# A change to a kernel

A Trainium2 kernel in raw Bass. Each change is traced through the code before it is run; then its result is given, and at the end why.

## The inputs

From the reference program:

~~~python
D_MODEL = 1024
BATCH = 1
SEQ = 256
DEPTH = 2
N_EVEN = (DEPTH + 1) // 2
N_ODD = DEPTH // 2
NORM_EPS = 1e-6
F32 = jnp.float32
GLA_HEADS = 4
GLA_DK = D_MODEL // 16
GLA_DV = D_MODEL // 8
GLA_RANK = 16
GLA_TAU = 16.0
GLA_CHUNK = 64
GLA_SIZES = (GLA_HEADS * GLA_DK, GLA_HEADS * GLA_DK, GLA_HEADS * GLA_DV, GLA_HEADS * GLA_DV, GLA_RANK)
GLA_COLS = 2 * GLA_HEADS * GLA_DK + 2 * GLA_HEADS * GLA_DV + GLA_RANK
RWKV_HEADS = 8
RWKV_N = 64
RWKV_WIDTH = RWKV_HEADS * RWKV_N
RWKV_LORA_W = 64
RWKV_LORA_A = 64
RWKV_LORA_G = 128
RWKV_CHUNK = 16
RWKV_DECAY_SCALE = 0.6065306597126334
RWKV_GN_EPS = RWKV_N * 1e-5
RWKV_L2_EPS = 1e-12
RWKV_SIZES = (RWKV_WIDTH, RWKV_LORA_W, RWKV_WIDTH, RWKV_WIDTH, RWKV_LORA_A, RWKV_LORA_G)
RWKV_COLS = 3 * RWKV_WIDTH + RWKV_LORA_W + RWKV_LORA_A + RWKV_LORA_G
AB_COLS = GLA_COLS + RWKV_COLS
LRU_WIDTH = D_MODEL // 2
LRU_BLOCKS = 4
LRU_BLOCK = LRU_WIDTH // LRU_BLOCKS
LRU_C = 8.0
LRU_CONV = 4
MLSTM_HEADS = 4
MLSTM_CONV = 4
def setup_inputs(seed=0):
    out = dict(first_inputs(seed))
    for name, value in second_inputs(seed + 1).items():
        if name != "x":
            out[name + "_2"] = value
    return out
def setup_inputs(seed=0):
    import zlib
    import numpy as np
    out = dict(_drawn_inputs(seed))
    spreads = {}
    factors = {'mem_norm_g': 4.593,
     'rwkv_k_k': 8.0,
     'rwkv_ln_g': 2.947,
     'lru_gate_b': 8.0,
     'mlstm_norm_g': 3.288,
     'norm_xattn_g': 5.324,
     'hgrn_lb_2': 3.476,
     'hgrn_norm_w_2': 3.215,
     'g_post_ffn_2': 3.926,
     'b_gu_2': 8.0,
     'b_down_2': 8.0}
    for name, (base, spread) in spreads.items():
        noise = np.random.default_rng([zlib.crc32(name.encode()), seed]).standard_normal(out[name].shape)
        drawn = base * np.exp(spread * noise) if base else spread * noise
        out[name] = jnp.asarray(drawn.astype(out[name].dtype))
    for name, factor in factors.items():
        out[name] = (out[name] * factor).astype(out[name].dtype)
    return out
~~~

## The kernel

This version passes the check below. Parts that the changes do not touch are left out, as marked.

~~~python
from contextlib import ExitStack, nullcontext
import numpy as np
import concourse.bass as bass
from concourse import mybir
F32 = mybir.dt.float32
ALU = mybir.AluOpType
ACT = mybir.ActivationFunctionType
AX = mybir.AxisListType.X
ADD, SUB, MUL, MAX, MIN = ALU.add, ALU.subtract, ALU.mult, ALU.max, ALU.min
T = 256
D = 1024
EPS = 1e-6
# ... lines 13 to 18 left out
SLOT = 4096
DFF = 2752
FLIGHT = 4
# ... lines 22 to 82 left out
    at, off = 0, {}
# ... lines 84 to 87 left out
def pack_vectors(x):
    mu = x["rwkv_mu"][0]
    src = {
# ... lines 91 to 158 left out
LOADS = """
# ... lines 160 to 166 left out
class Marks:
    def __init__(self):
        self.at, self.final = {}, False
    def put(self, name, value):
        if self.final:
            assert self.at[name] == value, (name, self.at[name], value)
        else:
            assert name not in self.at, name
            self.at[name] = value
    def get(self, name):
        return self.at[name] if self.final else self.at.get(name)
class Lane:
    def __init__(self, kind, e, marks, sems):
        self.kind, self.e, self.m, self.sems = kind, e, marks, sems
        self.sem, self.n, self.last, self.seen = None, 0, None, {}
        self.sides, self.due = [], None
    def begin(self, stage):
        self.sem, self.n = self.sems(stage + "_" + self.kind), 0
    def ge(self, token):
        if token is not None and self.e is not None and self.seen.get(token[0].name, 0) < token[1]:
            self.e.wait_ge(token[0], token[1])
            self.seen[token[0].name] = token[1]
    def wait_ge(self, *names):
        for name in names:
            self.ge(self.m.get(name))
    def signalled(self):
        self.n += 1
        self.last = (self.sem, self.n)
# ... lines 195 to 220 left out
        at = self.m.get("due " + name)
# ... lines 222 to 233 left out
    def unit(self, name):
        k = self.m.get("slot " + name)
        self.wait_ge("load " + name)
        return self.slots[0 if k is None else k]
    def used(self, name):
        self.m.put("used " + name, self.last)
class Vec(Lane):
    def tt(self, out, a, b, op):
        self.ge(self.last)
        if self.e is not None:
            self.e.tensor_tensor(out, a, b, op).then_inc(self.sem, 1)
        self.signalled()
    def ts(self, out, a, s1, s2, op0, op1):
        self.ge(self.last)
        if self.e is not None:
            if op1 is None:
                self.e.tensor_scalar(out, a, s1, None, op0).then_inc(self.sem, 1)
            else:
                self.e.tensor_scalar(out, a, s1, s2, op0, op1).then_inc(self.sem, 1)
        self.signalled()
    def stt(self, out, a, s, b, op0, op1, accum=None):
        self.ge(self.last)
        if self.e is not None:
            self.e.scalar_tensor_tensor(out, a, s, b, op0, op1, accum_out=accum).then_inc(self.sem, 1)
        self.signalled()
    def copy(self, out, a):
        self.ge(self.last)
        if self.e is not None:
            self.e.tensor_copy(out, a).then_inc(self.sem, 1)
        self.signalled()
    def recip(self, out, a):
        self.ge(self.last)
        if self.e is not None:
            self.e.reciprocal(out, a).then_inc(self.sem, 1)
        self.signalled()
    def memset(self, out, v):
        self.ge(self.last)
        if self.e is not None:
            self.e.memset(out, v).then_inc(self.sem, 1)
        self.signalled()
    def scan(self, out, d0, d1, init, op0, op1):
        self.ge(self.last)
        if self.e is not None:
            self.e.tensor_tensor_scan(out, d0, d1, init, op0, op1).then_inc(self.sem, 1)
        self.signalled()
    def reduce(self, out, a, op):
        self.ge(self.last)
        if self.e is not None:
            self.e.tensor_reduce(out, a, AX, op).then_inc(self.sem, 1)
        self.signalled()
    def max8(self, out, a):
        self.ge(self.last)
        if self.e is not None:
            self.e.max(out, a).then_inc(self.sem, 1)
        self.signalled()
class Scal(Lane):
    def act(self, out, a, func, scale=1.0, bias=0.0, accum=None):
        self.ge(self.last)
        if self.e is not None:
            self.e.activation(out, a, func, bias=bias, scale=scale, accum_out=accum).then_inc(self.sem, 1)
        self.signalled()
    def copy(self, out, a):
        self.ge(self.last)
        if self.e is not None:
            self.e.activation(out, a, ACT.Copy).then_inc(self.sem, 1)
# ... lines 299 to 303 left out
class Tens(Lane):
    def __init__(self, kind, e, marks, sems):
        super().__init__(kind, e, marks, sems)
# ... lines 307 to 318 left out
    def mm(self, out, lhsT, rhs, start, stop, sig=None):
        self.open = sig is None
        if self.e is not None:
            r = self.e.matmul(out, lhsT, rhs, start=start, stop=stop, skip_group_check=True)
            if sig is not None:
                r.then_inc(self.sem, 1)
# ... lines 325 to 327 left out
    def tr(self, out, a, ident, sig=None):
        self.open = sig is None
        if self.e is not None:
            r = self.e.transpose(out, a, ident)
            if sig is not None:
                r.then_inc(self.sem, 1)
# ... lines 334 to 336 left out
    def unit_part(self, name, part):
# ... lines 338 to 341 left out
        self.wait_ge(f"load {name}" if part is None else f"load {name} part {part}")
        k = self.m.get("slot " + name)
        return self.slots[0 if k is None else k]
    def used(self, name):
        assert not self.open, name
        super().used(name)
# ... lines 348 to 351 left out
    def occupy(self, name, k):
        before = self.occupant.get(k)
        self.occupant[k] = name
        self.m.put("bank " + name, k)
        if before is not None:
            self.wait_ge("free " + before)
        return self.banks[k]
    def tile(self, name, bank=None, hold=False):
# ... lines 360 to 362 left out
        self.m.put("fill " + name, self.steps)
# ... lines 364 to 383 left out
    def side_done(self, name):
        self.midway = False
        self.m.put("due " + name, self.steps + 1)
# ... lines 387 to 393 left out
    def fill(self, name, n):
        self.advance(n)
        self.m.put("fill " + name, self.steps)
    def drain(self, name):
        while self.sides:
            self.advance(1)
        self.m.put("fill " + name, self.steps)
    def settle(self, name):
        while self.midway:
            self.advance(1)
        self.m.put("fill " + name, self.steps)
class Feed(Lane):
    def __init__(self, kind, e, marks, sems):
        super().__init__(kind, e, marks, sems)
        self.i, self.holds, self.counts, self.order, self.offs = 0, {}, {}, [], {}
        self.ring = list(range(NSLOT))
        self.experts, self.since = [], {}
    def take(self, name):
        lent = self.m.at.get("lent " + name, ())
        while self.holds.get(self.ring[self.i % len(self.ring)]) in lent:
            self.i += 1
        k = self.ring[self.i % len(self.ring)]
        self.i += 1
        before = self.holds.get(k)
        self.holds[k] = name
        self.m.put("slot " + name, k)
        return k, before
    def join(self, k, *marks):
        at = self.i % len(self.ring)
        self.ring, self.i = [k] + self.ring[at:] + self.ring[:at], 0
        self.since[k] = marks
    def load_parts(self, names, srcs, parts):
        n = SLOT // parts
        taken = []
        for name in names:
            k, before = self.take(name)
            self.wait_ge("used " + before)
            taken.append(k)
        for part in range(parts):
            for name, src, k in zip(names, srcs, taken):
                sem = self.sems(f"slot{k}part{part}")
                self.ge(self.order[-PART_FLIGHT])
                self.order.append((sem, 16))
                if self.e is not None:
                    at = slice(part * n, (part + 1) * n)
                    self.e.dma_start(self.slots[k][:, at], src[:, at]).then_inc(sem, 16)
                self.m.put(f"load {name}" + (f" part {part}" if part < parts - 1 else ""), (sem, 16))
    def once(self, k, name, piece, *marks):
        self.m.put("slot " + name, k)
        self.wait_ge(*marks)
        self.ge(self.order[-FLIGHT])
        sem = self.sems(f"slot{k}")
        at, rows, src = piece
        if self.e is not None:
            self.e.dma_start(self.slots[k][0:rows, at:], src).then_inc(sem, 16)
        self.order.append((sem, 16))
        self.m.put("load " + name, (sem, 16))
    def reserve(self, name):
        k, before = self.take(name)
        self.m.put("load " + name, self.m.get("used " + before))
    def load(self, name, *pieces, ordered=True):
        k, before = self.take(name)
        if before is not None:
            self.wait_ge("used " + before)
        self.wait_ge(*self.since.pop(k, ()))
        self.counts[k] = self.counts.get(k, 0) + 16 * len(pieces)
        sem = self.sems(f"slot{k}")
        if ordered:
            if len(self.order) >= FLIGHT:
                self.ge(self.order[-FLIGHT])
            self.order.append((sem, self.counts[k]))
        for at, rows, src in pieces:
            n = int(np.prod(src.shape[1:]))
# ... lines 467 to 472 stand in the diff
        self.counts[name] = n
        if self.e is not None:
            self.e.dma_start(dst, src).then_inc(sem, 16)
        self.m.put(f"load {name}{n}", (sem, n))
class Arena:
    def __init__(self, tensor, size):
        self.t, self.size, self.at = tensor, size, 0
    def reset(self, at=0):
        self.at = at
    def get(self, *shape):
# ... lines 483 to 489 left out
        kw = {c: s for c, s in zip(names[:-1], shape[:-1])}
# ... lines 491 to 499 left out
def build(nc, dram, out):
    ctx = ExitStack()
    with ctx:
# ... lines 503 to 512 left out
        RG = sb("ring", NSLOT * SLOT)
        AN = (212863 // 4) - (nconst + ncol + 10 * D + 640 + (NSLOT + 1) * SLOT) - 96
        KV_ = sb("kv", SLOT)
# ... lines 516 to 521 left out
        EXTRA = TOP - 1056 - SLOT
# ... lines 523 to 526 left out
        Lane.slots = [RG[:, i * SLOT:(i + 1) * SLOT] for i in range(NSLOT)]
        Lane.slots += [KV_[:, :], AR.t[:, EXTRA:EXTRA + SLOT]]
        Lane.slots += [AR.t[:, EXTRA - SLOT:EXTRA], AR.t[:, EXTRA - 2 * SLOT:EXTRA - SLOT]]
        Lane.slots += [ALL[:, 2 * D + TOP:], ALL[:, 0:SLOT]]
        IN_KV, IN_EXTRA, IN_MOE, IN_MOE2, IN_MIX, ONCE = 3, 4, 5, 6, 7, 8
        made = {}
        def sems(name):
            if name not in made:
                made[name] = ctx.enter_context(nc.semaphore(name))
            return made[name]
        marks = Marks()
        cst, at = {}, 0
# ... lines 539 to 541 left out
        at = sum(consts[n].shape[1] for n in list(consts)[:list(consts).index("gla")])
# ... lines 543 to 560 left out
        OMU, NEG, at = {}, {}, 16
# ... lines 562 to 585 left out
        def rstd_tok_s(S, src, n):
            for i in range(2):
                S.act(XS[:, i, :], src[:, i, :], ACT.Square, accum=SS[:, i:i + 1])
# ... lines 589 to 596 left out
        def squares_s(S, src, n, ready, gain=None):
            for b in range(4):
                if ready is not None:
                    S.wait_ge(f"{ready}{b}")
# ... lines 601 to 606 left out
        def sum_p(P, n, src=SQ, part=None, b=None):
# ... lines 608 to 627 left out
        def root_v(V, n, out=None, eps=EPS):
# ... lines 629 to 636 left out
        def scaled_v(V, dst, src, gain, n, r=None, sig="x"):
# ... lines 638 to 684 left out
        def weight_sums_v(V, unit, spare, which, after=None):
            b = corners(V.unit(unit)[:, 0:4096])
            t1, t2, t4 = spare
            if 1 in which:
                if after is not None:
                    V.wait_ge(after)
                V.tt(t1, b[0][1], b[0][0], SUB)
                V.tt(t2, b[1][1], t1, SUB)
                V.mark(f"{unit}.t2")
            if 3 in which:
                V.tt(b[0][1], b[1][1], b[0][1], SUB)
                V.mark(f"{unit}.t3")
            if 4 in which:
                V.tt(t4, t2, b[1][0], SUB)
                V.mark(f"{unit}.t4")
        def tokens_half(bank):
            return bank[:, 0:256].rearrange("p (j t) -> p j t", j=2)
        def seven_p(P, unit, n, xn, spare, k0, first):
# ... lines 703 to 725 left out
            if not first:
                P.wait_ge(f"{n}.first")
# ... lines 728 to 750 left out
        def half_rows_p(P, acc, halves, unit, n, ready):
            w = P.unit(unit)[:, D:D + 512]
            P.wait_ge(ready)
# ... lines 754 to 759 left out
        def down_p(P, blocks, unit, per, n, ready=None, merged=1, before={}, at_last={}, halves=None):
# ... lines 761 to 765 left out
            for gs in passes:
# ... lines 767 to 773 left out
                for cb in range(8):
# ... lines 775 to 781 left out
                    for q, (kk, w) in enumerate(parts):
# ... lines 783 to 788 left out
                        if ready is not None:
                            P.wait_ge(ready(kk))
# ... lines 791 to 836 left out
        def mixer0_s(S):
            S.begin("in0")
            for b in range(4):
                if b % 2 == 0:
                    S.wait_ge(f"load x{b // 2}16")
# ... lines 842 to 845 left out
            S.wait_ge("load mem16")
# ... lines 847 to 861 left out
        def mixer0_v(V):
# ... lines 863 to 868 left out
            V.wait_ge("load cols16")
            for c in range(8):
                if c % 4 == 0:
                    V.wait_ge(f"load x{c // 4}16")
# ... lines 873 to 906 left out
        def mixer0_p(P):
# ... lines 908 to 911 left out
            P.wait_ge("load small016")
# ... lines 913 to 952 left out
        def front_p(P):
# ... lines 954 to 959 left out
            P.wait_ge("free m0.b1", "load lora64")
# ... lines 961 to 970 left out
            P.wait_ge("load const16")
# ... lines 972 to 985 left out
            def heads(n, ready, src):
                for j in (0, 2):
                    b = P.tile(f"{n}{j}")
                    P.wait_ge(ready)
# ... lines 990 to 1024 left out
            for n, src, ready in (("v", VV, "free rkv.v2"), ("a", EP, "rw.ep"), ("k", KE, "rw.ke"), ("b", BE, "rw.be")):
                P.fill("rw.f" + n, FILLS[1])
                for i in range(2):
                    b = P.tile(f"rw.t{n}{i}")
                    P.wait_ge(ready)
# ... lines 1030 to 1032 left out
        def front_s(S):
# ... lines 1034 to 1117 left out
            for n, dst, ready in (("a", ADt, "rw.ep"), ("k", KEt, "free rw.b2")):
                for i in range(2):
                    b = S.tile(f"rw.t{n}{i}")
                    S.wait_ge(ready)
                    S.copy(dst[:, i, :], b)
                    S.free(f"rw.t{n}{i}")
        def front_v(V):
# ... lines 1125 to 1137 left out
            V.wait_ge("load const16", "gla.sp")
# ... lines 1139 to 1215 left out
            for n, dst, ready in (("v", Vt, "rw.kk"), ("b", BEt, "rw.ke")):
                for i in range(2):
                    b = V.tile(f"rw.t{n}{i}")
                    V.wait_ge(ready)
                    V.copy(dst[:, i, :], b)
                    V.free(f"rw.t{n}{i}")
        def front_g(G):
            G.begin("gla")
            G.wait_ge("load const16", "rw.exps", "rw.a2s", "rw.a2")
# ... lines 1225 to 1266 left out
        def rwkv_p(P):
# ... lines 1268 to 1385 left out
            down_p(P, [MIX[:, c, :] for c in range(8)], "mixo0", 4, "mixo0",
                   ready=lambda kk: "gla.mix" if kk < 4 else "rw.mix1",
                   before={1: lambda: end("m", 1), 3: lambda: end("v", 1)})
# ... lines 1389 to 1431 left out
        def rwkv_v(V):
# ... lines 1433 to 1514 left out
            first = end(0)
# ... lines 1516 to 1584 left out
        def mix1_early_v(V):
# ... lines 1586 to 1591 left out
            V.wait_ge("load gates32")
# ... lines 1593 to 1596 left out
        def mix1_p(P):
# ... lines 1598 to 1612 left out
            def gates():
                P.fill("m1.f1", 2)
                for g in range(2):
                    for j in (0, 2):
                        b = P.tile(f"lru.{g}{j}")
                        P.wait_ge("load gates16", "lru.c")
# ... lines 1619 to 1683 left out
            down_p(P, [MIX[:, c, :] for c in range(8)], "mixo1", 4, "mixo1",
                   ready=lambda kk: "lru.mix" if kk < 4 else f"ml.mix{kk // 2 * 2 - 4}")
# ... lines 1686 to 1783 left out
        def mix1_v(V):
# ... lines 1785 to 1862 left out
            def done(j):
# ... lines 1864 to 1893 left out
        def cond_s(S):
            S.wait_ge("load cond16")
# ... lines 1896 to 1905 left out
        def modulated_v(V):
            V.wait_ge("m2.ge")
# ... lines 1908 to 1923 left out
        def xattn_p(P, n):
# ... lines 1925 to 1961 left out
            down_p(P, [MIX[:, c, :] for c in range(8)], f"wo{n}", 4, f"wo{n}",
                   ready=lambda kk: f"free {x}.o{kk // 2}")
        def xattn_s(S, n):
            S.begin(f"xa{n}")
            x = f"xa{n}"
# ... lines 1967 to 1970 left out
            else:
# ... lines 1972 to 1974 left out
                S.mark("m2.ge")
# ... lines 1976 to 2002 left out
        def xattn_v(V, n):
            V.begin(f"xa{n}")
            x = f"xa{n}"
# ... lines 2006 to 2046 left out
        CB2 = [AR.get(2, 256) for _ in range(2)]
        UB = AR.get(2, 256)
        FFN = [((b - a), [(c, min(128, b - a - c)) for c in range(0, b - a, 128)]) for (a, b), _ in ffn_groups()]
        FBLOCKS, FHALF = [AC[:, k, :] for k in range(21)], AC[:, 21, :]
        UG = XS_[:, 1536:2048].rearrange("p (q t) -> p q t", q=2)
        SEVENS, LAST = 10, 10
        LATE = CB2[1]
# ... lines 2054 to 2064 stand in the diff
            P.begin(f"ffn{n}")
            f = f"f{n}"
            def halves(w, b, w2, c1, name):
                for c in range(8):
                    P.mm(b[0:64, 256:512], w[:, c, c1:c1 + 64], XT[:, c, :], c == 0, c == 7)
                    P.mm(b[64:128, 256:512], w[:, c, w2 + c1:w2 + c1 + 64], XT[:, c, :], c == 0, c == 7,
                         sig=name if c == 7 else None)
            w2, tiles = FFN[LAST]
            P.main, P.i = [2], 0
            w = P.unit(f"up{n}.{LAST}")[:, 0:16 * w2].rearrange("p (k n) -> p k n", k=8)
            names = [f"{f}.u{LAST}", f"{f}.g{LAST}"]
            for name, c0 in zip(names, (0, w2)):
# ... lines 2077 to 2083 left out
            P.used(f"up{n}.{LAST}")
            for g in range(SEVENS):
                seven_p(P, f"up{n}.{g}", f"{f}.{g}", f, SPARE[n][g % 2], first_bank(g), g == 0)
            P.main, P.i = [0, 1, 2, 3], 0
            down_p(P, FBLOCKS, f"dn{n}", 4, f"dn{n}", ready=lambda kk: f"{f}.ac{kk}", merged=2,
                   halves=FHALF)
        def ffn_s(S, n):
            S.begin(f"ffn{n}")
            f = f"f{n}"
            squares_s(S, HT, f, f"wo{n}.h", gain=coff["ffn_g"] + 8 * n)
# ... lines 2094 to 2108 left out
            def first(g):
                S.wait_ge(f"{f}.{g}.p1")
                if g:
                    S.wait_ge(f"{f}.{g - 1}.u2" if g > 1 else f"{f}.0.c11")
                S.copy(FIRST, tokens_half(S.banks[first_bank(g)]))
                S.mark(f"{f}.{g}.first")
            def copied(g):
                S.wait_ge(f"{f}.{g}.p2", f"{f}.c{g - 1}")
                S.copy(UB[:, :, 0:128], tokens_half(S.banks[first_bank(g)]))
                S.free(f"{f}.{g}a")
                S.mark(f"{f}.{g}.c11")
            first(0)
# ... lines 2121 to 2131 stand in the diff
            silu(SEVENS - 1)
            S.table(LNEXP)
            if n == 0:
                mix1_early_s(S)
        def ffn_v(V, n):
            V.begin(f"ffn{n}")
            f = f"f{n}"
# ... lines 2139 to 2147 left out
            def gated(g):
                gates = LATE if g == LAST else UG
                for q, (c1, cw) in enumerate(FFN[g][1]):
                    V.wait_ge(f"{f}.s{g}{q}")
                    cb, at = CB2[g % 2][0:cw, q, :], g * 2 + q
                    V.tt(AC[0:cw, at, :], gates[0:cw, q, :], cb, MUL)
                    if cw == 64:
# ... lines 2155 to 2162 stand in the diff
                V.tt(UB[0:64, 1, :], b[0:64, 256:512], RB[0:64], MUL)
                V.mark(f"{f}.u{LAST}.in")
                V.tt(LATE[0:64, 1, :], b[64:128, 256:512], RB[64:128], MUL)
                V.free(f"{f}.u{LAST}")
# ... lines 2167 to 2173 stand in the diff
                one, six, five, seven = (tokens_half(V.banks[first_bank(g) + k]) for k in range(4))
                if g:
                    sums(g + 1, 1)
                V.wait_ge(f"{m}.first", f"{m}.p6")
                V.tt(U2, FIRST, six, ADD)
                V.mark(f"{m}.u2")
# ... lines 2180 to 2185 stand in the diff
                V.wait_ge(f"{m}.p7")
                V.tt(U3, U2, seven, ADD)
                V.free(f"{m}c")
                if g:
                    gated(before)
                V.wait_ge(f"{m}.p5")
                V.tt(UG[:, :, 128:256], U3, five, ADD)
                V.mark(f"{m}.c22")
                if g == 0:
                    conv(before)
                    V.wait_ge(f"{m}.p2")
# ... lines 2197 to 2202 stand in the diff
                if g:
                    V.wait_ge(f"{m}.c11")
                V.tt(UB[:, :, 128:256], U3, six, SUB)
                V.free(f"{m}e")
                V.mark(f"{f}.u{g}.in")
                V.wait_ge(f"{m}.p3")
                V.tt(UG[:, :, 0:128], U2, five, ADD)
                V.free(f"{m}d")
            conv(SEVENS - 1)
            gated(SEVENS - 1)
# ... lines 2213 to 2235 left out
        SPLIT = ((0, slice(0, 128)), (1, slice(128, 384)))
        def att_p(P):
            oa = None
            for k in range(10):
# ... lines 2240 to 2254 left out
                if k >= 2:
# ... lines 2256 to 2258 left out
                    vs = slice(hd * 64, hd * 64 + 64)
# ... lines 2260 to 2267 left out
            P.m.put("due at.sq", P.steps + 1)
            yield True
            P.m.put("due at.o", P.steps + 1)
# ... lines 2271 to 2346 left out
        def mixer2_p(P):
# ... lines 2348 to 2370 left out
            def states(*cs):
                bs = []
                for c in cs:
                    bs.append(P.tile(f"hg.s{c}", bank=6 if c == 6 else None))
# ... lines 2375 to 2411 left out
            down_p(P, [MIX[:, c, :] for c in range(8)], "out2", 4, "out2",
                   ready=lambda kk: "free at.y1" if kk < 4 else "free hg.y1",
                   before={4: lambda: (turned(0), outputs(1)), 7: lambda: turned(1)},
# ... lines 2415 to 2625 left out
        counts = {}
        def moe_head_p(P):
# ... lines 2628 to 2638 left out
            P.wait_ge("load router32")
# ... lines 2640 to 2662 left out
        def biases_p(P):
            P.wait_ge("load b_down64")
# ... lines 2665 to 2711 left out
        def moe_head_v(V):
# ... lines 2713 to 2724 left out
            V.wait_ge("load router32")
# ... lines 2726 to 2742 left out
            V.wait_ge("mo.ge")
# ... lines 2744 to 2751 left out
            route_g(V, JOBS[0])
# ... lines 2753 to 2771 left out
        def sorted_v(V):
# ... lines 2773 to 2776 left out
            V.mark("mo.order")
# ... lines 2778 to 2793 left out
        def route_p(P, q, n):
# ... lines 2795 to 2802 left out
            if n != JOBS[0]:
# ... lines 2804 to 2817 left out
        def route_g(lane, n):
            width = 128 // len(GROUPS[n])
            rank, gate = (RK, GT) if n[0] == "e" else (RKP, GTP)
            parts = [(slice(g * width, (g + 1) * width), [rank[:, i, e:e + 1] for i in range(2)],
# ... lines 2822 to 2832 left out
            for i in range(2):
                lane.ts(GGM[:, i, o], cst["iota"][:, 0:o.stop - o.start], rank[i], gate[i], ALU.is_equal, MUL)
        def units_of(n, what, count):
            return [f"{n}.{what}.{g}" for g in range(count)]
        def expand_p(P, b, x, units, first, sig, ready=None):
            width = 128 // len(units)
            w = [P.unit(u).rearrange("p (k n) -> p k n", k=8) for u in units]
# ... lines 2840 to 2849 stand in the diff
            width = 128 // len(units)
            w = [P.unit(u).rearrange("p (s k n) -> p s k n", s=PARTS, k=8) for u in units]
            for c in range(8):
                for g in range(len(units)):
                    o = slice(g * width, (g + 1) * width)
                    P.mm(b[o, :], x[:, c, o], w[g][:, :, c, :], c == 0, c == 7,
                         sig=sig if (c == 7 and g == len(units) - 1) else None)
            for u in units:
                P.used(u)
        def columns(part):
            return slice(512 // PARTS * part, 512 // PARTS * (part + 1))
        def narrow_parts_p(P, n, x, units, q):
            width = 128 // len(units)
            def scattered(half, part, source):
                o = columns(part) if half else slice(0, 512)
# ... lines 2865 to 2871 left out
            for part in range(PARTS):
                last = part == PARTS - 1
                w = [P.unit_part(u, None if last else part).rearrange("p (s k n) -> p s k n", s=PARTS, k=8)
                     for u in units]
                b = P.tile(f"{n}.d1{part}")
                for c in range(8):
                    for g in range(len(units)):
                        o = slice(g * width, (g + 1) * width)
                        P.mm(b[o, 0:512 // PARTS], x[:, c, o], w[g][:, part, c, :], c == 0, c == 7,
                             sig=f"{n}.d1{part}" if (c == 7 and g == len(units) - 1) else None)
                if last:
                    for u in units:
                        P.used(u)
# ... lines 2885 to 2887 left out
        def up_biases_p(P, n, k, sel):
            b = [P.tile(f"{n}.h{k}{gl}", hold=True) for gl in range(2)]
            for gl in range(2):
                rows = slice((k * 2 + gl) * 32, (k * 2 + gl) * 32 + 32)
                P.mm(b[gl], sel[rows, :], BG[rows, :], True, False, sig=f"{n}.b{k}" if gl else None)
            return b
        def up_p(P, n, q, k, count, sel, between=None):
            ready = None
            if (n, k) == (JOBS[0], 0):
                P.wait_ge("load bg16", "mo.s0")
                b = up_biases_p(P, n, k, sel)
                route_p(P, q, n)
                ready = [f"free {n}.x{half}" for half in range(2)]
            else:
                P.wait_ge("load bg16", f"free {n}.s", f"{n}.gm", "mo.s0")
                b = up_biases_p(P, n, k, sel)
            for gl in range(2):
                if gl and between is not None:
                    between()
                expand_p(P, b[gl], xgs[q], units_of(n, f"gu{k}{gl}", count), False, f"{n}.h{k}{gl}",
                         None if gl else ready)
            P.release(f"{n}.h{k}0")
            P.release(f"{n}.h{k}1")
        def scratch_of(n, k):
            if (n, k) == (JOBS[0], 0):
                return [DEAD[:, D + h * 512:D + h * 512 + 512] for h in range(2)]
            return tmp[k]
        def up_v(V, n, k, before, between=None):
# ... lines 2916 to 2922 left out
            if before is not None:
                V.wait_ge(before)
# ... lines 2925 to 2930 left out
        def up_s(S, n, k, before):
            if before is not None:
                S.wait_ge(before)
# ... lines 2934 to 2946 left out
        def contract_p(P, n, count):
            P.wait_ge(f"free {n}.t0", f"free {n}.t1")
            for k in range(2):
                if (n, k) == (JOBS[-1], 1):
                    narrow_parts_p(P, n, ats, units_of(n, "dn1", count), (len(JOBS) - 1) % 2)
                    continue
                b = P.tile(f"{n}.d{k}")
                narrow_p(P, b, ats, units_of(n, f"dn{k}", count), f"{n}.d{k}")
        def contract_s(S, n):
            for k in range(1 if n == JOBS[-1] else 2):
# ... lines 2957 to 2968 left out
        JOBS = "e0 e1 p0 p1 q0 w0 p2 p3 p4 p5 p6 p7 p8 w1 q1".split()
        REST_AT, COUNT_AT = 2, 6
        def moe_p(P):
            P.warm("mo.w2", ident, cst["tri"], 2)
            P.main, P.i = list(range(Y_BANK)), 0
            for at, n in enumerate(JOBS):
                late, q = JOBS[at - 1] if at else None, at % 2
                sel = SELP[q]
                def first():
                    if late is not None:
                        turn_act_p(P, late, 1)
                    else:
                        gates_p(P, n)
# ... lines 2982 to 3047 left out
        def moe_g(G):
            G.begin("moe")
            G.wait_ge("mo.h3")
            for at, n in enumerate(JOBS):
                table, es = cst["id4"] if n[0] == "e" else PERM, GROUPS[n]
                if at > 1:
                    G.wait_ge("mo.pt", f"{JOBS[at - 2]}.b1")
# ... lines 3055 to 3059 left out
                G.wait_ge("mo.rkd", "mo.gt", f"{JOBS[at - 1]}.s")
# ... lines 3061 to 3065 left out
        def rounds(lane, body, again):
            lane.begin("round")
            before = dict(lane.seen)
# ... lines 3069 to 3142 left out
        def squares_of(S, k, n):
            half, o = STEPS[k]
            for i in range(2):
                if i:
                    S.wait_ge(f"{n}.y{k}1")
                elif k > 1:
# ... lines 3149 to 3151 left out
        def gained_v(V, k, n):
            half, o = STEPS[k]
            c = slice(half * 512 + o.start, half * 512 + o.stop)
            for i in (1, 0):
                if i == 0:
                    V.wait_ge(f"{n}.q{k}0")
                elif k > 1:
# ... lines 3159 to 3175 left out
        def again(lane, what):
            if lane.e is not None:
                lane.e.wait_ge(sems("s_again"), 1)
# ... lines 3179 to 3186 left out
        def again_p(P):
            if P.e is not None:
                P.e.sem_inc(sems("s_again"), 1)
# ... lines 3190 to 3194 left out
        def result_at(lane):
            k = lane.m.get(f"slot {JOBS[-1]}.dn0.0")
            return lane.slots[0 if k is None else k][:, 0:2 * D].rearrange("p (i d) -> p i d", i=2)
# ... lines 3198 to 3209 left out
        def out_f(F, n):
            for i in range(2):
                F.wait_ge(f"{n}.h{i}")
                if F.e is not None:
                    F.e.dma_start(out[i * 128:(i + 1) * 128, :], result_at(F)[:, i, :]).then_inc(sems("s_out"), 16)
        def tensor(P):
            P.begin("start")
# ... lines 3217 to 3228 left out
        def scalar(S):
            S.begin("start")
# ... lines 3231 to 3248 left out
        def vector(V):
            V.begin("start")
# ... lines 3251 to 3259 left out
            moe_head_v(V)
            moe_v(V)
            end_v(V, "end")
            rounds(V, lambda r: round_v(V, r), again_v)
        def gpsimd(G):
            G.begin("start")
# ... lines 3266 to 3273 stand in the diff
            def flat(name, parts, n):
                o = F.offs.get(name, 0)
                F.offs[name] = o + parts * n
                return dram[name][o:o + parts * n].rearrange("(p n) -> p n", p=parts)
            def block(name):
                what, _, n = name.partition(".")
# ... lines 3280 to 3282 left out
                if what in ("up0", "up1"):
                    at, size = (128 * 16 * sum(f[0] for f in FFN[k0:k1]) for k0, k1 in ((0, int(n)), (int(n), int(n) + 1)))
                    return [(0, 128, dram[what][at:at + size].rearrange("(p n) -> p n", p=128))]
                if what in ("dn0", "dn1"):
                    at = int(n) * 4 * 128 * D
                    size = 4 * D if int(n) < 5 else D + 512
                    return [(0, 128, dram[what][at:at + 128 * size].rearrange("(p n) -> p n", p=128))]
                size = 128 * 4 * D
                src = dram[what][int(n) * size:(int(n) + 1) * size]
                return [(0, 128, src.rearrange("(p n) -> p n", p=128))]
            def expert_loads(n, what, u):
                per = 4 if what == "gu" else 2
                name = f"gu{u // 2}{u % 2}" if what == "gu" else f"dn{u}"
                if n[0] == "e":
                    for g, e in enumerate(GROUPS[n]):
                        F.load(f"{n}.{name}.{g}", (0, 128, dram[what][e * per + u]))
                    return
                for g, e in enumerate(F.experts):
                    src = dram[what][bass.ds(e * per + u, 1)].rearrange("a p n -> (a p) n")
                    F.load(f"{n}.{name}.{g}", (0, 128, src), ordered=n[0] != "r")
            def chosen(c):
                return F.e.value_load(NI[0:1, c:c + 1], min_val=0, max_val=NEXP - 1) if F.e is not None else 0
            first = dram["ab_small"][0:128 * 8 * 272].rearrange("(p n) -> p n", p=128)
            F.get("x0", HT_[:, 0:1024], dram["x"][:, 0:1024])
            F.get("cols", COL[:, :], dram["cols"])
            F.get("small0", F.slots[0][:, 0:4 * 272], first[:, 0:4 * 272])
            F.get("x1", HT_[:, 1024:2048], dram["x"][:, 1024:2048])
            for name in LOADS.split():
                if name == "rw_scratch":
                    F.reserve(name)
                    continue
                if name == "wq0.0":
                    F.join(IN_EXTRA, "rw.y1")
                if name == "up1.0":
                    F.join(IN_KV, "xa1.o3")
                if name == "up0.10":
                    F.wait_ge("mixo0.a3")
                    F.get("cond", CROW, dram["cond"].partition_broadcast(128))
                    F.get("gates", GW.rearrange("p g e -> p (g e)"), dram["lru_gw"])
                    F.get("gates", QKVR, dram["ml_qkv"])
                F.load(name, *block(name))
                if name == "ab_small":
                    F.get("mem", MX_[:, :], dram["mem"])
                if name == "ab.0":
                    F.get("const", C_[:, :], dram["consts"])
                if name == "ab.2":
                    F.wait_ge("nm.ss")
                    for dst, src in (("al", "gla_al"), ("w2", "rw_w2"), ("a2", "rw_a2"), ("g2", "rw_g2")):
                        F.get("lora", LORA[dst], dram[src])
            def first_loads(u):
                for g, e in enumerate(GROUPS[JOBS[0]]):
# ... lines 3334 to 3337 left out
                    if (u, g) != (2, 1):
                        F.load(f"{JOBS[0]}.gu{u // 2}{u % 2}.{g}", (0, 128, dram["gu"][e * 4 + u]))
            def second_loads():
                e, f = GROUPS[JOBS[1]], GROUPS[JOBS[0]]
                F.join(IN_MIX, "out2.a3")
                F.load(f"{JOBS[1]}.gu00.0", (0, 128, dram["gu"][e[0] * 4]))
                F.once(ONCE, f"{JOBS[0]}.gu10.1", (0, 128, dram["gu"][f[1] * 4 + 2]), "mo.t11")
# ... lines 3345 to 3351 stand in the diff
            held = {}
            for at, n in enumerate(JOBS):
                if n[0] != "e":
                    F.wait_ge("mo.order")
                    held[n] = [chosen(16 + e) for e in GROUPS[n]]
                for k in range(2):
                    for gl in range(2):
                        F.experts = held.get(n)
                        if at == 0:
# ... lines 3361 to 3366 stand in the diff
                        F.experts = held.get(JOBS[at - 1])
                        expert_loads(JOBS[at - 1], "dne", 0)
                        expert_loads(JOBS[at - 1], "dne", 1)
            F.experts, n = held.get(JOBS[-1]), JOBS[-1]
            expert_loads(n, "dne", 0)
            F.load_parts(units_of(n, "dn1", len(GROUPS[n])),
                         [dram["dne"][bass.ds(e * 2 + 1, 1)].rearrange("a p n -> (a p) n") for e in F.experts], PARTS)
# ... lines 3374 to 3376 left out
            with ExitStack() as first:
                if F.e is not None:
                    first.enter_context(F.e.If(count > 0))
                    F.e.wait_ge(sems("s_out"), 32)
                with ExitStack() as asked:
                    for r in range(ROUNDS):
# ... lines 3383 to 3385 left out
                        for u in range(4):
                            expert_loads(f"r{r}", "gu", u)
# ... lines 3388 to 3390 left out
                if F.e is not None:
                    F.e.wait_ge(sems("s_out"), 64)
            if F.e is not None:
                F.e.wait_ge(sems("s_out"), 32)
        kinds = (("tensor", Tens, tensor), ("vector", Vec, vector), ("scalar", Scal, scalar), ("gpsimd", Vec, gpsimd),
                 ("sync", Feed, sync))
        for kind, lane, program in kinds:
            counted = lane(kind, None, marks, sems)
            program(counted)
            if kind == "tensor":
                asked = [u for u in counted.asked if u[0] != "r" and u.partition(".")[0] not in GROUPS]
                order = [u for u in LOADS.split() if u in asked]
                assert asked == order, " ".join(asked)
# ... lines 3404 to 3406 left out
        def _(e):
            sync(Feed("sync", e, marks, sems))
        @block.vector
        def _(e):
            vector(Vec("vector", e, marks, sems))
        @block.gpsimd
        def _(e):
            gpsimd(Vec("gpsimd", e, marks, sems))
        @block.scalar
        def _(e):
            scalar(Scal("scalar", e, marks, sems))
        @block.tensor
        def _(e):
            tensor(Tens("tensor", e, marks, sems))
def arrays(x):
# ... lines 3422 to 3443 left out
    for n in range(2):
# ... lines 3445 to 3448 left out
        a[f"up{n}"] = pack_cols(x["ffn_w_up"][n], ffn_groups())
        a[f"dn{n}"] = pack_rows(x["ffn_w_down"][n], 4)
    gu = x["w_gu_2"][0]
    a["gu"] = gu.reshape(NEXP, 8, 128, 2, 2, 512).transpose(0, 4, 3, 2, 1, 5).reshape(NEXP * 4, 128, 4096)
# ... lines 3453 to 3471 left out
~~~

## The check

Each version is built for the chip and then run in the instruction-level simulator with its race detector on. The run must end, and the outputs must be finite and agree with the reference within bounds. A version can fail by a data race, a semaphore race, a deadlock, NaN or inf, wrong values, a read of memory that it has not written, or a refusal by the build. The simulator fills memory that was never written with NaN and refuses most reads of bytes that still belong to an earlier tile.

## Change 1, to the kernel above

~~~diff
--- before.py
+++ after.py
@@ -467,6 +467,21 @@
             if self.e is not None:
                 self.e.dma_start(self.slots[k][0:rows, at:at + n], src).then_inc(sem, 16)
         self.m.put("load " + name, (sem, self.counts[k]))
+    def load_halves(self, names, srcs, first_half):
+        taken = [self.take(name) for name in names]
+        for h in range(2):
+            for name, src, (k, before) in zip(names, srcs, taken):
+                self.wait_ge("used " + before if h else first_half)
+                self.ge(self.order[-FLIGHT])
+                self.counts[k] += 16
+                sem = self.sems(f"slot{k}")
+                if h:
+                    self.order.append((sem, self.counts[k]))
+                if self.e is not None:
+                    at = slice(h * SLOT // 2, (h + 1) * SLOT // 2)
+                    self.e.dma_start(self.slots[k][:, at], src[:, at]).then_inc(sem, 16)
+        for name, (k, before) in zip(names, taken):
+            self.m.put("load " + name, (self.sems(f"slot{k}"), self.counts[k]))
     def get(self, name, dst, src):
         sem = self.sems("s_" + name)
         n = self.counts.get(name, 0) + 16
@@ -2054,11 +2069,6 @@
         quarter = lambda t, *at: [t[:, o:o + 1024].rearrange("p (q n) -> p q n", q=4) for o in at]
         SPARE = [[quarter(KV_, 0, 1024, 2048), quarter(AR.t, 10752, 11776, 13312)],
                  [quarter(AR.t, 8192, 9216, 10240), quarter(AR.t, 11264, 12288, 13312)]]
-        def ffn_g(G, n):
-            G.begin(f"ffn{n}")
-            G.wait_ge(f"xa{n}.o3")
-            for g in range(2):
-                weight_sums_v(G, f"up{n}.{g}", SPARE[n][g], (1, 3, 4))
         def first_bank(g):
             return 4 - 4 * (g % 2)
         def ffn_p(P, n):
@@ -2121,11 +2131,9 @@
             S.free(f"{f}.0a")
             tap(LAST)
             silu(LAST)
-            first(1)
             tap(0)
             for g in range(1, SEVENS):
-                if g > 1:
-                    first(g)
+                first(g)
                 silu(g - 1)
                 copied(g)
                 tap(g)
@@ -2155,8 +2163,8 @@
                         V.tt(AC[64:128, at, :], gates[0:cw, q, :], cb, MUL)
                     V.mark(f"{f}.ac{at}")
             def sums(g, *which):
-                if 1 < g < SEVENS:
-                    weight_sums_v(V, f"up{n}.{g}", SPARE[n][g % 2], which, f"used up{n}.{g - 2}")
+                if g < SEVENS:
+                    weight_sums_v(V, f"up{n}.{g}", SPARE[n][g % 2], which, f"used up{n}.{g - 2}" if g > 1 else None)
             def last_in():
                 b = V.got(f"{f}.u{LAST}")
                 V.tt(UB[:, 0, :], b[:, 0:256], RB, MUL)
@@ -2167,7 +2175,9 @@
                 b = V.got(f"{f}.g{LAST}")
                 V.tt(LATE[:, 0, :], b[:, 0:256], RB, MUL)
                 V.free(f"{f}.g{LAST}")
+            sums(0, 1)
             root_v(V, f)
+            sums(0, 3, 4)
             halved_v(V, f, (f"{f}.u{LAST}", f"{f}.g{LAST}"))
             for g in range(SEVENS):
                 m, before = f"{f}.{g}", g - 1 if g else LAST
@@ -2180,6 +2190,7 @@
                 V.free(f"{m}b")
                 if g == 0:
                     last_in()
+                    sums(1, 1)
                 else:
                     conv(before)
                     sums(g + 1, 3)
@@ -2197,6 +2208,7 @@
                     V.tt(UB[:, :, 0:128], FIRST, tokens_half(V.banks[3]), ADD)
                     V.free(f"{m}f")
                     V.mark(f"{m}.c11")
+                    sums(1, 3)
                     gated(before)
                 sums(g + 1, 4)
                 V.wait_ge(f"{m}.p4")
@@ -2840,10 +2852,11 @@
             for c in range(8):
                 if ready is not None and c % 4 == 0:
                     P.wait_ge(ready[c // 4])
+                done = sig if c == 7 else f"{sig} half" if ready is not None and c == 3 else None
                 for g in range(len(units)):
                     o = slice(g * width, (g + 1) * width)
                     P.mm(b[o, :], x[:, c, o], w[g][:, c, :], first and c == 0, c == 7,
-                         sig=sig if (c == 7 and g == len(units) - 1) else None)
+                         sig=done if g == len(units) - 1 else None)
             for u in units:
                 P.used(u)
         def narrow_p(P, b, x, units, sig):
@@ -3266,8 +3279,6 @@
             G.wait_ge("load const16")
             front_g(G)
             rwkv_g(G)
-            ffn_g(G, 0)
-            ffn_g(G, 1)
             moe_g(G)
             G.m.put("moe.end gpsimd", G.last)
         def sync(F):
@@ -3345,7 +3356,9 @@
                 F.wait_ge("mo.pg1")
                 for r, (_, half) in enumerate(TURNS):
                     F.get("b_down", BDOWN[32 * r:32 * r + 32, :], dram["b_down"][:, half * 512:half * 512 + 512])
-                F.load(f"{JOBS[1]}.gu00.1", (0, 128, dram["gu"][e[1] * 4]))
+                F.load_halves([f"{JOBS[1]}.gu00.1", f"{JOBS[1]}.gu01.0"],
+                              [dram["gu"][e[1] * 4], dram["gu"][e[0] * 4 + 1]], f"{JOBS[0]}.h00 half")
+                F.load(f"{JOBS[1]}.gu01.1", (0, 128, dram["gu"][e[1] * 4 + 1]))
             F.get("bg", BG, dram["b_gu"])
             F.get("router", ROUTER[:, 0:256], flat("router", 128, 256))
             F.get("router", ROUTER[:, 256:288], dram["b_router"].partition_broadcast(128))
@@ -3361,6 +3374,8 @@
                             first_loads(k * 2 + gl)
                         elif (at, k, gl) == (1, 0, 0):
                             second_loads()
+                        elif (at, k, gl) == (1, 0, 1):
+                            continue
                         else:
                             expert_loads(n, "gu", k * 2 + gl)
                     if at and k == 0:
~~~

### Trace

1. The hunks in order.
 - `load_halves` (Feed): two ring slots, each filled by two DMAs of 2048 columns, +16 each on `slot{k}`.
 - `ffn_g` deleted: GpSimd's weight sums for groups 0 and 1.
 - `ffn_s`: `first(1)` moves from before `tap(0)` to after it.
 - `sums`: guard `1 < g < SEVENS` becomes `g < SEVENS`; `after` is None for g of 0 or 1.
 - `ffn_v`: `sums(0, 1)` and `sums(0, 3, 4)` around `root_v`; `sums(1, 1)` and `sums(1, 3)` in trip 0.
 - `expand_p`: an extra signal `{sig} half` at c == 3 when `ready` is given.
 - `gpsimd`: two `ffn_g` calls removed.
 - `second_loads`: `load_halves` for `e1.gu00.1` and `e1.gu01.0`, then `e1.gu01.1`.
 - Job loop: `(1, 0, 1)` now continues.

2. Which slots does `load_halves` take? `IN_KV` = 3 is the first index after the ring slots, so NSLOT is 3. KV and EXTRA are joined in the LOADS loop; MOE and MOE2 would make 7. Those two joins are not printed (perhaps among lines 3334 to 3337). `first_loads` puts 4 x 2 - 1 = 7 units in the ring, the eighth going to ONCE. `join` sets the new slot first and the oldest next, so `e1.gu00.0` takes IN_MIX and the next two takes are the slots of `e0.gu00.0` and `e0.gu00.1`. That matches the signal chosen, `e0.h00 half`.

3. Does that signal cover the bytes overwritten? `expand_p` views a unit as `p (k n)` with k=8, n=512. Trips c = 0..3 read columns 0..2047, exactly `slice(0, SLOT // 2)`. The loop has c outside and g inside, and the signal is on g == len-1 at c == 3, so both units' first halves have been read. The Trainium skill's TensorE page states that matmuls start and complete in program order, so this increment follows every earlier read. At c = 4..7 only columns 2048..4095 are read. The second half waits for `"used " + before`, put after the c == 7 signal. The conditional parses as `("used " + before) if h else first_half`. Both halves are ordered.

4. Is the name produced? `ready` is a list only for `(JOBS[0], 0)` and is passed only for gl == 0, where sig is `e0.h00`. So `e0.h00 half` is put once. The tail of `mm` is left out, but every other sig goes through the same path. At c == 7 `done` is sig, so `P.used` still finds `open` false.

5. Can `slot{k}` be met wrongly? Take a base count B from the e0 load. The halves add 16 and 16; the consumer waits for B+32, which needs both whatever their finishing order. The DMA page warns that two in-flight DMAs sharing a semaphore spoil an intermediate wait; no wait for B+16 exists, because `order` gets only B+32. Waits for B: TensorE's precedes its matmuls and therefore the half signal; Feed's flight waits look four back, and when the halves are issued the last four entries are `gu11.0`, `gu11.1`, `e1.gu00.0`, `e0.gu10.1`. The older wait is behind it in Feed's program. No increment can race a wait.

6. Does Feed's new wait deadlock? `up_p` waits for `load bg16` before the first `expand_p`, and in the diff `F.get("bg", ...)` stands below `load_halves`. Does Feed wait for the half before loading bg? The indentation decides: `F.get("bg"` is at the level of `def second_loads()`, so it runs in `sync` before the job loop, while `second_loads` is called at (1, 0, 0). The e0 units are also issued in trip 0. The `mo.pg1` wait stays where it was, ahead of the new one. The half signal needs nothing issued later, so the wait can be met.

7. Are e1's units complete? Before: gu00.0, gu00.1, then u = 1 for two experts. Now gu00.1 and gu01.0 come from `e[1] * 4` and `e[0] * 4 + 1`, gu01.1 from `e[1] * 4 + 1`; `continue` skips only the duplicate. Order in the ring is unchanged, and the e0 dne loads follow as before.

8. Weight sums on VectorE: is each made exactly once? Group 0: (1), then (3, 4). Group 1, in trip g = 0: `if g` skips the first call; `sums(1, 1)` follows `last_in`; the else branch with `sums(g + 1, 3)` is not run; `sums(1, 3)` comes in the c11 block; `sums(g + 1, 4)` is now live. Group 2 in trip 1 has 1, 3, 4 as before; trip 9 asks for group 10, which is refused. Step 1 reads `b[0][1]` before step 3 overwrites it, and 4 reads t2 from 1. Marks t2, t3, t4 keep their names.

9. The removed block carried `G.wait_ge(f"xa{n}.o3")`, protecting SPARE from attention's last readers. What orders VectorE's `sums(0, 1)` after it? `squares_s` waits for `wo{n}.h` marks; ScalarE is the waiter and GpSimd cannot access PSUM, so the wo tiles are taken by VectorE, in `xattn_v`, ahead of `ffn_v`. The wo products need every `free xa.o`, hence come after o3 on TensorE. The lines that mark h are left out; the dependency is the only reading the printed waits allow. GpSimd's next work waits for `mo.h3` itself.

10. Do the later writes to `SPARE[n][1]` damage anything? GpSimd used to write it unordered with the rest of ffn's opening, so nothing else could hold it then. Group 3 rewrites it only after `used up{n}.1`. The unit in its slot is read by VectorE before the t marks that TensorE needs before `used`.

11. Could VectorE block on `load up{n}.1` in a cycle? TensorE asks for up10, up0, up1; with a ring of 4 or 5 the slot reused belongs to a unit read before ffn's group 0, so its `used` does not need later VectorE work. `sums(0, 1)` before `root_v` waits only for up0, likewise.

12. `first(1)` after `tap(0)`: `tap(0)` is served by VectorE's trip 0 (`u0.in`), which needs TensorE's group 0 only. FIRST is overwritten after `0.c11`, when trip 0 has finished with it. VectorE in trip 1 waits for `1.first`, by which time trip 0's marks are all out. For g > 1 the order tap, first, silu was already so. No cycle forms.

13. The riskiest access is the early half-slot DMA; the c == 3 signal and the `used` wait close it, given the ring position of step 2, which rests partly on unseen joins. The next is SPARE without the o3 wait, closed through wo. No fault is found on the printed lines; the forecast is a pass.

Verdict before the run: it passes the check (chance of passing: 84 in 100).

### Result

The version passed the check. It also gave the right result on a Trainium2 chip.

## Why change 1 passed

A near version failed with a semaphore race:

~~~text
SemaphoreRace: SP (I-358) waits for semaphore $153 slot4 >= 304, which can be met by SP (I-348) (incremented it to 304) and also by SP (I-353) (incremented it to 320): on hardware the wait may pass after either.
~~~

From that version to this one:

~~~diff
--- before.py
+++ after.py
@@ -476,5 +476,6 @@
                 self.counts[k] += 16
                 sem = self.sems(f"slot{k}")
-                self.order.append((sem, self.counts[k]))
+                if h:
+                    self.order.append((sem, self.counts[k]))
                 if self.e is not None:
                     at = slice(h * SLOT // 2, (h + 1) * SLOT // 2)
~~~

The easiest place to break is the shared count in `load_halves`: both halves of a slot add 16 to one `slot{k}`, and the second may be issued while the first is in flight. A wait for the middle value can then be met by either half's increments.

The near version appended every count to `order`. After the four half-loads, `order[-FLIGHT]` with FLIGHT = 4 is the first half of the first unit, so the next load, `e1.gu01.1`, waited for that middle value. The message fits: `slot4 >= 304`, reached by I-348, with I-353 taking it to 320 before the wait at I-358. That I-358 is the flight wait of this load is likely; the message gives only counts and ids.

`if h:` keeps the middle count out of `order`, so flight waits use the full count, and the mark "load " + name is put only after the loop. The refusal comes from the message; the Trainium skill's DMA page gives the ground: two DMAs in flight on one semaphore can fill each other's count.

The early overwrite itself rests on `done`: the signal at c == 3 follows both units' reads of columns 0 to 2047, and the second half waits for "used " + before.

The trace in hindsight. The forecast was right. Step 5 decided it: `order` gets only B+32, so nothing waits for B+16; the near run shows the fault this prevents.

Step 6, "The e0 units are also issued in trip 0": the printed code skips (2, 1) there and issues `e0.gu10.1` by `F.once` in `second_loads`, still before `load_halves`.

Step 12, "which needs TensorE's group 0 only": before `u0.in`, VectorE's trip 0 also runs `last_in`, `gated(LAST)` and now `sums(1, ...)`, so it needs LAST's products, ScalarE's silu and the load of `up{n}.1`.

Steps 2, 9, 11 and 12 rested on left-out joins, the marks of `wo{n}.h`, LOADS and the body of `tap`. The pass settles these for the runs made.

To carry over. When one load is split into two DMAs that share a semaphore, check every list that may later be waited on, a flight limit included, for the middle count; only the full count is safe while both may be in flight.
